# A change to a kernel

A Trainium2 kernel in Tile. Each change is traced through the code before it is run; then its result is given, and at the end why.

## The inputs

From the reference program:

~~~python
D_MODEL = 1024
BATCH = 1
SEQ = 256
DEPTH = 2
GRID_W = 64
CTX_LEN = 256
N_MIXERS = 2
HEAD_DIM = 64
N_HEADS = D_MODEL // HEAD_DIM
A_KV_HEADS = 4
A_GROUPS = N_HEADS // A_KV_HEADS
A_WINDOW = 128
A_BLOCK = 128
A_INNER = N_HEADS * HEAD_DIM
A_KV_DIM = A_KV_HEADS * HEAD_DIM
A_IN_DIM = 2 * A_INNER + 2 * A_KV_DIM
B_KH_MAX = 8
B_KW = 16
B_QW = 16
B_REG_W = 2 * B_KW
B_INNER = N_HEADS * HEAD_DIM
B_IN_DIM = 4 * B_INNER
ROPE_BASE = 10000.0
LN_EPS = 1e-5
NEG_INF = -1e30
DEEPNORM_ALPHA = (2.0 * DEPTH) ** 0.25
DEEPNORM_BETA = (8.0 * DEPTH) ** -0.25
N_LAYERS_A = (DEPTH + 1) // 2
N_LAYERS_B = DEPTH // 2
DEPTH_2 = 1
D_MIX = D_MODEL
D_ATTN = D_MIX // 2
N_HEADS_2 = D_ATTN // HEAD_DIM
D_CONV = D_MIX - D_ATTN
D_IN = 3 * D_ATTN + 2 * D_CONV
CONV_WIDTH = 31
DILATED_BRANCHES = ((128, 1), (512, 4), (2048, 16))
ATTN_BLOCK = 128
N_GROUPS = 4
EXPERTS_PER_GROUP = 8
N_EXPERTS = N_GROUPS * EXPERTS_PER_GROUP
TOP_K_INNER = 2
D_EXPERT = D_MODEL // 2
MOE_BLOCK = 256
def setup_inputs(seed=0):
    out = dict(first_inputs(seed))
    for name, value in second_inputs(seed + 1).items():
        if name != "x":
            out[name + "_2"] = value
    return out
def setup_inputs(seed=0):
    import zlib
    import numpy as np
    out = dict(_drawn_inputs(seed))
    spreads = {}
    factors = {'b_ada': 8.0,
     'a_sink': 8.0,
     'b_rel_bias': 4.073,
     'b_mod_2': 5.274,
     'g_norm1_2': 8.0,
     'conv_b_2': 6.868,
     'conv_ln_g_2': 8.0,
     'conv_ln_b_2': 8.0,
     'g_norm2_2': 4.923,
     'b_router_group_2': 8.0,
     'b_router_expert_2': 8.0}
    for name, (base, spread) in spreads.items():
        noise = np.random.default_rng([zlib.crc32(name.encode()), seed]).standard_normal(out[name].shape)
        drawn = base * np.exp(spread * noise) if base else spread * noise
        out[name] = __import__('jax').numpy.asarray(drawn.astype(out[name].dtype))
    for name, factor in factors.items():
        out[name] = (out[name] * factor).astype(out[name].dtype)
    return out
~~~

## The kernel

This version passes the check below. Parts that the changes do not touch are left out, as marked.

~~~python
import math
from contextlib import ExitStack
import numpy as np
import concourse.bass as bass
import concourse.tile as tile
from concourse import mybir
F32 = mybir.dt.float32
F32R = mybir.dt.float32r
BF = mybir.dt.bfloat16
I32 = mybir.dt.int32
U32 = mybir.dt.uint32
AF = mybir.ActivationFunctionType
OP = mybir.AluOpType
AX = mybir.AxisListType
PSUM = bass.MemoryType.PSUM
DRAM = bass.MemoryType.DRAM
P = 128
D = 1024
KT = 8
T = 256
# ... lines 21 to 23 left out
BIG = 1.0e30
NE = 32
DE = 512
NH2 = 8
DC = 512
CW = 31
# ... lines 30 to 38 stand in the diff
def MARK(nc, name):
    pass
class Net:
    def __init__(self, tc, d, dbg=None):
        self.tc, self.nc, self.d, self.dbg = tc, tc.nc, d, dbg or {}
        self.cut = 5
        self.ahead = 1
        self.fill = []
    def plan(self):
# ... lines 48 to 53 left out
        def ada1(v):
            def f():
                o = self.cp.tile([P, 2, KT], F32, name=f"ada1_{v}")
# ... lines 57 to 104 left out
    def wsplit(self, n):
        nc = self.nc
        while len(self.wsp) < min(n, len(self.wseq)):
# ... lines 108 to 113 left out
            nc.vector.tensor_tensor(lo[:, :c], raw[:, :c], hi[:, :c].bitcast(F32), op=OP.subtract)
            if c < KT:
                nc.gpsimd.tensor_tensor(lo[:, c:], raw[:, c:], hi[:, c:].bitcast(F32), op=OP.subtract)
# ... lines 117 to 134 left out
        ps = self.ps.tile([P, 256], F32, name="mm", bufs=3)
# ... lines 136 to 142 left out
    def vec_fm(self, src, st, bias, outs):
        nc = self.nc
        ps = self.vec(src, st)
        sb = self.sm.tile([P, 256], F32, name="vec_sb", bufs=2)
        nc.scalar.copy(sb, ps)
        pt = self.ps.tile([P, 2, P], F32, name="t", bufs=2)
        for i in range(2):
            nc.tensor.transpose(pt[:, i, :], sb[:, i * P:(i + 1) * P], self.ident)
        v = pt.rearrange("p i (j c) -> p c j i", c=32)
        for r, o in enumerate(outs):
            nc.vector.tensor_tensor(o.rearrange("p (j i) -> p j i", i=2), v[:, r],
                                    bias.rearrange("p (j i) -> p j i", i=2), op=OP.add)
    def vec_row(self, src, st, n, nrow):
        nc = self.nc
        ps = self.vec(src, st)
# ... lines 158 to 161 left out
        sb = self.sm.tile([P, 256], F32, name="vec_sb", bufs=2)
        nc.vector.tensor_tensor(sb, ps, br, op=OP.add)
# ... lines 164 to 167 left out
    def row_tile(self, pool, dr_row, name, bufs=1):
# ... lines 169 to 171 left out
    def softmax(self, st, width, nm, extra):
        nc = self.nc
        l = self.sm.tile([P, 2], F32, name="l", bufs=6)
        nc.scalar.activation(st[:, :width + extra], st[:, :width + extra], AF.Exp, bias=nm, scale=-1.0,
                             accum_out=l[:, 0:1])
        nc.vector.reciprocal(l[:, 1:2], l[:, 0:1])
        nc.vector.tensor_scalar(st[:, :width], st[:, :width], l[:, 1:2], None, op0=OP.mult)
    def gate_sg(self, ps, sg):
        nc = self.nc
        th = self.lp.tile(list(sg.shape), F32, name="th", bufs=1)
        nc.scalar.activation(th, ps, AF.Tanh, scale=0.5)
        nc.vector.scalar_tensor_tensor(sg, th, 1.0, ps, op0=OP.add, op1=OP.mult)
    def run(self):
        tc, nc, d = self.tc, self.nc, self.d
        es = ExitStack()
        with es:
            cp = es.enter_context(tc.tile_pool(name="consts", bufs=1))
            self.sm = es.enter_context(tc.tile_pool(name="small", bufs=1))
            self.dp = es.enter_context(tc.tile_pool(name="dram", bufs=1, space=DRAM))
            self.cp = cp
            with tc.tile_pool(name="wp", bufs=1, side="right") as wp, tc.tile_pool(name="psd", bufs=1, space=PSUM) as ps:
# ... lines 193 to 197 left out
                self.sp = sps.enter_context(tc.tile_pool(name="slab", bufs=1, side="right"))
                ogs = ExitStack()
                ogp = ogs.enter_context(tc.tile_pool(name="oga", bufs=1, side="right"))
                self.layer_a(ogp)
                keep = es.enter_context(tc.tile_pool(name="keep", bufs=1))
                self.h1 = self.x2 = keep.tile([P, 2, D], F32, name="h")
                with tc.tile_pool(name="ub", bufs=1) as ubp:
# ... lines 205 to 208 left out
                with tc.tile_pool(name="c1", bufs=1, side="right") as c1:
                    with tc.tile_pool(name="cw", bufs=1, side="right") as cw, tc.tile_pool(name="slab2", bufs=1, side="right") as sp:
# ... lines 211 to 217 left out
                    self.mp = es.enter_context(tc.tile_pool(name="moe", bufs=1, reuse_waits="tile"))
                    self.ea = es.enter_context(tc.tile_pool(name="ea", bufs=1, reuse_waits="tile"))
                    self.experts()
                    self.load(NA)
                    lg = self.out_c(c1)
            with tc.tile_pool(name="psm", bufs=1, space=PSUM, reuse_waits="tile") as pm:
                with tc.tile_pool(name="eb", bufs=1, side="right", reuse_waits="tile") as eb:
                    self.eb = eb
                    self.load(NA + NB)
                    with tc.tile_pool(name="mw", bufs=1, side="right", reuse_waits="tile") as mw:
                        self.mw = mw
                        with tc.tile_pool(name="route", bufs=1, side="right") as rp:
                            self.route(rp, pm, lg)
                        self.moe(pm)
                with tc.tile_pool(name="fin", bufs=1, side="right", reuse_waits="tile") as fp:
                    self.final(fp, pm)
    def setup(self):
        nc, d, cp = self.nc, self.d, self.cp
        self.ident = cp.tile([P, P], F32, name="ident")
        nc.sync.dma_start(self.ident, d["c_ident"])
        ct = self.wp.tile([P, KT, 3], F32, name="ct")
        nc.sync.dma_start(ct, d["cT"])
        self.bfm = self.wp.tile([P, 96], F32, name="bfm")
        nc.scalar.dma_start(self.bfm, d["bfm"])
        self.sta = self.wp.tile([P, KT, 32], F32, name="sta")
# ... lines 243 to 246 left out
        nc.scalar.activation(th, ct, AF.Tanh, scale=0.5)
# ... lines 248 to 250 left out
    def setup2(self):
        nc, d, cp = self.nc, self.d, self.cp
        self.nsink = self.wp.tile([P, NH], F32, name="nsink")
        nc.sync.dma_start(self.nsink, bass.AP(tensor=d["sink"].tensor, offset=d["sink"].offset, ap=[[0, P], [1, NH]]))
        self.fmv = cp.tile([P, d["fmv"].shape[1]], F32, name="fmv")
        nc.sync.dma_start(self.fmv, d["fmv"])
        self.wr = cp.tile([P, KT, 40], F32, name="wr")
        nc.sync.dma_start(self.wr, d["wr"])
        self.br = cp.tile([P, 40], F32, name="br")
        nc.sync.dma_start(self.br, bass.AP(tensor=d["br"].tensor, offset=d["br"].offset, ap=[[0, P], [1, 40]]))
        self.tri = cp.tile([P, 2, P], F32, name="tri")
        nc.sync.dma_start(self.tri, d["c_tri"])
        self.iota = cp.tile([P, 65], F32, name="iota")
        nc.sync.dma_start(self.iota, d["c_iota"])
    def mod_fm(self, v, one):
        o = self.cp.tile([P, KT], F32, name=f"mod{v}")
# ... lines 267 to 270 left out
    def layer_a(self, ogp):
        tc, nc, d = self.tc, self.nc, self.d
        with ExitStack() as es:
            a1 = es.enter_context(tc.tile_pool(name="a1", bufs=1))
            xp = ExitStack()
            xpool = xp.enter_context(tc.tile_pool(name="xp", bufs=1, reuse_waits="tile"))
# ... lines 277 to 282 left out
            allt = slice(0, 512)
            ss = a1.tile([P, 2, 2, KT], F32, name="scsh")
# ... lines 285 to 298 left out
            for ks in ((0,), (1,), (2, 3), (4, 5), (6, 7)):
# ... lines 300 to 308 left out
                sb = self.sm.tile([P, 256], F32, name="vec_sb", bufs=2)
                nc.scalar.copy(sb[:m, :P], ps[:m])
                pt = self.ps.tile([P, 2, n, 32], F32, name="t", bufs=2)
                nc.tensor.transpose(pt.rearrange("p a k r -> p (a k r)"), sb[:m, :P], self.ident[:m, :m])
                k2 = slice(ks[0], ks[0] + n)
                for a in range(2):
                    nc.vector.tensor_tensor(ss[:, a, :, k2], pt[:, a].rearrange("p k r -> p r k")[:, 0:2],
                                            b1[:, a, None, k2].to_broadcast([P, 2, n]), op=OP.add)
# ... lines 317 to 335 left out
            a3 = es.enter_context(tc.tile_pool(name="a3", bufs=1, reuse_waits="tile"))
# ... lines 337 to 345 left out
            a2 = self.lp = es.enter_context(tc.tile_pool(name="a2", bufs=1, reuse_waits="tile"))
# ... lines 347 to 402 left out
    def att_a(self, j, QS, sg, KH, KL, V, mask, a2):
# ... lines 404 to 406 left out
        for s in range(2):
# ... lines 408 to 410 left out
            for qt in range(2):
                S = self.ps.tile([P, 512], F32, name="s", bufs=2)
# ... lines 413 to 421 left out
                pt = self.ps.tile([P, 4, P], F32, name="t", bufs=2)
# ... lines 423 to 426 left out
            S = self.ps.tile([P, 2, 256], F32, name="s", bufs=2)
            pt = self.ps.tile([P, 2, 256], F32, name="t", bufs=2)
# ... lines 429 to 456 left out
        nc.vector.tensor_tensor(yg, y, gate, op=OP.mult)
        nc.vector.scalar_tensor_tensor(out, h, ALPHA, yg, op0=OP.mult, op1=OP.add)
        nc.vector.bn_stats(stats[:, c, :], out)
    def rsqrt(self, v, sc, eps, w, name="rs", tiles=None):
        nc = self.nc
        e = nc.vector
        a, y, t = tiles or [self.sm.tile([P, w], F32, name=f"{name}_{n}", bufs=2) for n in "ayt"]
        e.tensor_scalar(a, v, sc, eps, op0=OP.mult, op1=OP.add)
        nc.vector.tensor_scalar(t.bitcast(I32), a.bitcast(I32), 1, None, op0=OP.arith_shift_right)
        nc.vector.tensor_scalar(y.bitcast(I32), t.bitcast(I32), -1.0, 1597463007.0, op0=OP.mult, op1=OP.add)
        for _ in range(3):
            e.tensor_tensor(t, y, y, op=OP.mult)
            e.scalar_tensor_tensor(t, t, -0.5, a, op0=OP.mult, op1=OP.mult)
            e.scalar_tensor_tensor(y, t, 1.5, y, op0=OP.add, op1=OP.mult)
        return y
    def ln_norm(self, t, stats):
# ... lines 473 to 475 left out
        rs = self.rsqrt(mv[:, 1:2], 1.0, 1e-5, 1)
        nc.vector.tensor_scalar(t, t, mv[:, 0:1], rs, op0=OP.subtract, op1=OP.mult)
    def to_u(self, src, sc, bi, uhi, ulo, c0, pool, buf=("uf", 3)):
        nc = self.nc
        for k2 in range(4):
            pt = self.ps.tile([P, 2, 256], F32, name="t", bufs=2)
# ... lines 482 to 498 left out
        nc.vector.tensor_tensor(c, c, sh, op=OP.add)
        return a, c
    def out_a(self, ubp, ogp):
# ... lines 502 to 507 left out
        sh, sc = self.mod["a", 0], self.mod["a", 1]
        fm = self.fmv
        ab = [self.mod_ab(fm[:, 0:8], fm[:, 16:24], sc[:, r], sh[:, r], f"mb{r}") for r in range(2)]
        with tc.tile_pool(name="o1", bufs=1, side="right") as o1:
# ... lines 512 to 542 left out
    def q_dup(self, ps, qf, QD, scale=0.125):
# ... lines 544 to 558 left out
    def layer_b(self):
# ... lines 560 to 562 left out
        with ExitStack() as es:
# ... lines 564 to 566 left out
            with tc.tile_pool(name="b2", bufs=1, side="right") as b2:
                self.lp = b2
                bias = [b2.tile([P, 2, 512], F32, name=f"bias{i}") for i in range(2)]
                for t in bias:
                    nc.gpsimd.memset(t[:, :, 256:], 0.0)
                for G in range(4):
# ... lines 573 to 605 left out
                    for m in range(2):
# ... lines 607 to 610 left out
                        for s in range(2):
# ... lines 612 to 615 left out
                            for qt in range(2):
                                S = self.ps.tile([P, 512], F32, name="s", bufs=2)
# ... lines 618 to 620 left out
                                st = b2.tile([P, 512], F32, name="st", bufs=4)
                                nm = self.sm.tile([P, 1], F32, name="nm", bufs=6)
                                nc.vector.tensor_tensor_reduce(st, S, bt[:, qt, :], -1.0, BIG, OP.add, OP.min, nm)
                                self.softmax(st, 512, nm, 0)
                                pt = self.ps.tile([P, 4, P], F32, name="t", bufs=2)
                                for kt in range(4):
                                    nc.tensor.transpose(pt[:, kt, :], st[:, kt * P:kt * P + P], self.ident)
                                nc.scalar.copy(PT[s][:, :, qt * P:qt * P + P], pt)
# ... lines 629 to 634 left out
                        og = b2.tile([P, 256], F32, name="og", bufs=2)
                        nc.vector.tensor_tensor(og, O, sg[:, m], op=OP.mult)
                        nc.scalar.copy(oghi[:, j, :], og)
                        nc.gpsimd.tensor_tensor(oglo[:, j, :], og, oghi[:, j, :].bitcast(F32), op=OP.subtract)
            MARK(nc, "B.out")
            with tc.tile_pool(name="b3", bufs=1, side="right") as b3:
                gate = self.row_tile(b3, self.row[1][0], "gate")
                lng = self.row_tile(b3, d["lnrow"][2], "lng")
                lnb = self.row_tile(b3, d["lnrow"][3], "lnb")
                st = [self.sm.tile([P, 4, 6], F32, name=f"st{t}", bufs=1) for t in range(2)]
                for c in range(4):
                    w = self.split("wb_out", c)
                    cs = slice(c * 256, c * 256 + 256)
                    for t in range(2):
                        y = self.ps.tile([P, 256], F32, name="mm", bufs=3)
                        self.mm3(y, (oghi, oglo), w, slice(t * P, t * P + P), slice(0, 256))
                        self.ln_part(y, gate[:, cs], self.h1[:, t, cs], self.x2[:, t, cs], st[t], c)
                mv = self.sm.tile([P, 2, 2], F32, name="mv2")
                for t in range(2):
                    nc.vector.bn_aggr(mv[:, t], st[t])
                rs = self.rsqrt(mv[:, :, 1], 1.0, 1e-5, 2, "rms")
                for t in range(2):
                    x2 = self.x2[:, t, :]
                    nc.vector.scalar_tensor_tensor(x2, x2, mv[:, t, 0:1], lng, op0=OP.subtract, op1=OP.mult)
                for t in range(2):
                    x2 = self.x2[:, t, :]
                    nc.vector.scalar_tensor_tensor(x2, x2, rs[:, t:t + 1], lnb, op0=OP.mult, op1=OP.add)
                self.dump("x2", self.x2)
    def block_c(self, c1):
        tc, nc, d = self.tc, self.nc, self.d
        fm, cp = self.fmv, self.cp
        x2 = self.x2
# ... lines 667 to 675 left out
        with tc.tile_pool(name="c2", bufs=1) as c2:
            cu = c2.tile([P, 4, CW - 1 + T], F32, name="cu")
            xn = c2.tile([P, 2, D], F32, name="xn")
            acc, sq = (xn[:, i].rearrange("p (j t) -> p j t", t=T) for i in range(2))
            ones = c2.tile([P, P], F32, name="ones")
            rsb = [c2.tile([P, T], F32, name=f"crs{i}") for i in range(3)]
            uhi = c2.tile([P, KT, 256], F32R, name="uchi")
            ulo = c2.tile([P, KT, 256], F32R, name="uclo")
            self.rms_rows(x2, xn)
            a1 = cp.tile([P, KT], F32, name="a1c")
            nc.vector.tensor_tensor(a1, gn1, mod[1], op=OP.mult)
            self.to_u([xn[:, 0], xn[:, 1]], a1, mod[0], uhi, ulo, 0, c2, ("stc", 4))
            self.filler()
            u = (uhi, ulo)
            allt = slice(0, 256)
            MARK(nc, "C.conv")
            nc.gpsimd.memset(cu[:, :, :CW - 1], 0.0)
            cwh = cp.tile([P, 4, CW], F32, name="cwh")
            nc.vector.tensor_scalar(cwh, cw, 0.5, None, op0=OP.mult)
            for c in range(2):
                wa = self.split("wc_in", 6 + c)
                pa = self.ps.tile([P, 2, 256], F32, name="mm", bufs=3)
                for m in range(2):
                    self.mm3(pa[:, m], wa, u, slice(m * P, m * P + P), allt)
                wb = self.split("wc_in", 8 + c)
                pb = self.ps.tile([P, 2, 256], F32, name="mm", bufs=3)
                for m in range(2):
                    self.mm3(pb[:, m], wb, u, slice(m * P, m * P + P), allt)
# ... lines 704 to 713 stand in the diff
                            ct = c2.tile([P, T], F32, name="ctap", bufs=3)
                            nc.gpsimd.tensor_scalar(ct, x, cwh[:, j, w:w + 1], 0.0, op0=OP.mult, op1=OP.add)
                            nc.gpsimd.tensor_tensor(a, a, ct, op=OP.add)
                    elif w == 0:
                        nc.vector.tensor_scalar(a, x, cwh[:, j, 0:1], cb[:, j:j + 1], op0=OP.mult, op1=OP.add)
                    else:
                        nc.vector.scalar_tensor_tensor(a, x, cwh[:, j, w:w + 1], a, op0=OP.mult, op1=OP.add)
# ... lines 721 to 723 left out
            V = c2.tile([P, 2, 512], F32, name="Vc")
            for c in range(2):
                w = self.split("wc_in", 2 + c)
                ps = self.ps.tile([P, 2, 256], F32, name="mm", bufs=3)
                for m in range(2):
                    self.mm3(ps[:, m], w, u, slice(m * P, m * P + P), allt)
                KS = c2.tile([P, 2, 2, 256], F32R, name="KSc", bufs=2)
# ... lines 731 to 733 left out
                for t in range(2):
                    self.mm3(ps[:, t], u, w, slice(t * P, t * P + P), slice(0, 256))
# ... lines 736 to 738 left out
                for m in range(2):
                    self.mm3(ps[:, m], w, u, slice(m * P, m * P + P), allt)
                QD = c2.tile([P, 2, 2, 2, 256], F32R, name="QDc", bufs=1)
                self.q_dup(ps, c2.tile([P, 2, 256], F32, name="cth", bufs=1), QD)
                for m in (2 * c, 2 * c + 1):
                    PT = [None, None]
                    for s in range(2):
                        h = 2 * m + s
                        bt = c2.tile([P, 2, 256], F32, name="btc", bufs=2)
                        nc.sync.dma_start(bt, d["c_dil"][h])
                        PT[s] = c2.tile([P, 3, P], F32, name="PTc", bufs=4)
                        pt = self.ps.tile([P, 3, P], F32, name="t", bufs=2)
                        S = self.ps.tile([P, 2, 256], F32, name="s", bufs=2)
                        for qt in range(2):
                            for part in range(2):
                                nc.tensor.matmul(S[:, qt], QD[:, part, s, m % 2, qt * P:qt * P + P], KS[:, s, m % 2, :],
                                                 start=part == 0, stop=part == 1)
                        for qt in range(2):
                            n = P + qt * P
                            st = c2.tile([P, 256], F32, name="stc", bufs=4)
                            nm = self.sm.tile([P, 1], F32, name="nm", bufs=6)
                            nc.vector.tensor_tensor_reduce(st[:, :n], S[:, qt, :n], bt[:, qt, :n], -1.0, BIG,
                                                           OP.add, OP.min, nm)
                            self.softmax(st, n, nm, 0)
                            for kt in range(qt + 1):
                                nc.tensor.transpose(pt[:, qt + kt, :], st[:, kt * P:kt * P + P], self.ident)
                        nc.scalar.copy(PT[s], pt)
# ... lines 766 to 769 left out
                    for s in range(2):
                        v = slice((2 * m + s) * 64, (2 * m + s) * 64 + 64)
# ... lines 772 to 774 left out
                                         skip_group_check=True)
                    nc.scalar.copy(mhi[:, m, :], O)
                    nc.vector.tensor_tensor(mlo[:, m, :], O, mhi[:, m, :].bitcast(F32), op=OP.subtract)
                    if c and m < 3:
                        self.filler(2)
                        self.bias_c(c1)
# ... lines 781 to 786 stand in the diff
            for j in range(4):
                nc.tensor.matmul(mu, ones, acc[:, j], start=j == 0, stop=j == 3)
            for j in range(4):
                nc.vector.tensor_tensor(acc[:, j], acc[:, j], mu, op=OP.subtract)
                nc.scalar.activation(sq[:, j], acc[:, j], AF.Square)
            var = self.ps.tile([P, 256], F32, name="mm", bufs=3)
            for j in range(4):
                nc.tensor.matmul(var, ones, sq[:, j], start=j == 0, stop=j == 3)
            rs = self.rsqrt(var, 1.0, 1e-6, T, tiles=rsb)
            for j in range(4):
                nc.vector.tensor_tensor(acc[:, j], acc[:, j], rs, op=OP.mult)
                nc.scalar.activation(acc[:, j], acc[:, j], AF.Identity, bias=cbb[:, j:j + 1], scale=cg[:, j:j + 1])
                nc.scalar.activation(sq[:, j], acc[:, j], AF.Tanh, scale=0.5)
                nc.vector.scalar_tensor_tensor(acc[:, j], sq[:, j], 1.0, acc[:, j], op0=OP.add, op1=OP.mult)
                nc.scalar.mul(mhi[:, 4 + j, :], acc[:, j], 0.5)
                nc.vector.scalar_tensor_tensor(mlo[:, 4 + j, :], acc[:, j], 0.5, mhi[:, 4 + j, :].bitcast(F32),
                                               op0=OP.mult, op1=OP.subtract)
            self.dump("mix", mhi.bitcast(F32))
    def bias_c(self, c1):
        nc = self.nc
        self.a2 = self.cp.tile([P, KT], F32, name="a2c")
        nc.vector.tensor_tensor(self.a2, self.fmv[:, 40:48], self.mod[4], op=OP.mult)
        self.b2 = self.mod[3]
        bw = c1.tile([P, KT, 40], F32, name="bw")
        nc.vector.tensor_tensor(bw, self.wr, self.b2[:, :, None].to_broadcast([P, KT, 40]), op=OP.mult)
        pb = self.ps.tile([P, 40], F32, name="mm", bufs=3)
        for k in range(KT):
            nc.tensor.matmul(pb, self.tri[:, 1], bw[:, k, :], start=k == 0, stop=k == KT - 1)
        self.rb = c1.tile([P, 40], F32, name="rb")
        nc.vector.tensor_tensor(self.rb, pb, self.br, op=OP.add)
    def out_c(self, c1):
        nc, d = self.nc, self.d
        x2 = self.x2
        MARK(nc, "C.out")
        gate = self.row_tile(c1, self.row[2][0], "gate")
        sq = c1.tile([P, 2, 4], F32, name="sq")
        lp = [self.ps.tile([P, 40], F32, name="s", bufs=2) for t in range(2)]
        for c in range(4):
            w = self.split("wc_out", c)
            cc = slice(c * 256, c * 256 + 256)
            for t in range(2):
                y = self.ps.tile([P, 256], F32, name="mm", bufs=3)
                self.mm3(y, self.mix, w, slice(t * P, t * P + P), slice(0, 256), (4, 5, 6, 7, 0, 1, 2, 3))
                yg = self.sm.tile([P, 256], F32, name="vec_sb", bufs=2)
                nc.vector.tensor_tensor(yg, y, gate[:, cc], op=OP.mult)
                nc.vector.tensor_tensor(x2[:, t, cc], x2[:, t, cc], yg, op=OP.add)
                junk = c1.tile([P, 256], F32, name="junk", bufs=1)
                nc.scalar.activation(junk, x2[:, t, cc], AF.Square, accum_out=sq[:, t, c:c + 1])
            pt = self.ps.tile([P, 2, 256], F32, name="t", bufs=2)
            for t in range(2):
                for i in range(2):
                    k = 2 * c + i
                    nc.tensor.transpose(pt[:, i, t * P:t * P + P], x2[:, t, k * P:k * P + P], self.ident)
            for i in range(2):
                k = 2 * c + i
                h2T = c1.tile([P, 256], F32, name="h2T", bufs=2)
                nc.scalar.activation(h2T, pt[:, i, :], AF.Copy, scale=self.a2[:, k:k + 1])
                for t in range(2):
                    nc.tensor.matmul(lp[t], h2T[:, t * P:t * P + P], self.wr[:, k, :], start=k == 0, stop=k == KT - 1)
# ... lines 846 to 852 stand in the diff
        nc.vector.memset(lg[:, :, 36:], -3.0e38)
        return lg
    def rms_rows(self, x, out):
        nc = self.nc
        ss = self.sm.tile([P, 2], F32, name="ss", bufs=2)
        for t in range(2):
            nc.scalar.activation(out[:, t, :], x[:, t, :], AF.Square, accum_out=ss[:, t:t + 1])
        rs = self.rsqrt(ss, 1.0 / D, 1e-6, 2, "rms")
        for t in range(2):
            nc.vector.tensor_scalar(out[:, t, :], x[:, t, :], rs[:, t:t + 1], None, op0=OP.mult)
# ... lines 863 to 871 stand in the diff
        sv = rp.tile([P, 8, 2], F32, name="sv")
        ge = rp.tile([P, 2, 4], F32, name="ge")
        oh = rp.tile([P, 2, 4], F32, name="oh")
        em = rp.tile([P, 2, 4, 8], F32, name="em")
        E = rp.tile([P, 2, 2, 32], F32, name="E")
        for t in range(2):
# ... lines 878 to 881 left out
        for t in range(2):
            nc.scalar.activation(ge[:, t], lg[:, t, 32:36], AF.Exp, bias=sv[:, 0, t:t + 1], scale=1.0,
                                 accum_out=sv[:, 1, t:t + 1])
        nc.vector.tensor_tensor(oh, iota[:, None, 0:4].to_broadcast([P, 2, 4]), idf[:, 0, :, 0:1].to_broadcast([P, 2, 4]),
                                op=OP.is_equal)
        nc.vector.tensor_scalar(oh, oh, BIG, -BIG, op0=OP.mult, op1=OP.add)
        nc.vector.tensor_tensor(em, lg[:, :, 0:32].rearrange("p t (g e) -> p t g e", e=8),
                                oh[:, :, :, None].to_broadcast([P, 2, 4, 8]), op=OP.add)
# ... lines 890 to 893 left out
        nc.vector.tensor_tensor(sv[:, 2], top[:, 1, :, 1], top[:, 1, :, 0], op=OP.subtract)
        nc.scalar.activation(sv[:, 3], sv[:, 2], AF.Exp)
        nc.vector.scalar_tensor_tensor(sv[:, 4], sv[:, 3], 1.0, sv[:, 1], op0=OP.add, op1=OP.mult)
        nc.vector.reciprocal(sv[:, 5], sv[:, 4])
        nc.vector.tensor_tensor(sv[:, 6], sv[:, 5], sv[:, 3], op=OP.mult)
        for j in range(2):
            nc.vector.tensor_tensor(E[:, j], iota[:, None, 0:32].to_broadcast([P, 2, 32]),
# ... lines 901 to 910 stand in the diff
        nc.vector.tensor_tensor(W, E[:, 0], E[:, 1], op=OP.add)
        pp = ps.tile([P, 3, 32], F32, name="pp", tag="x")
        nc.tensor.matmul(pp[:, 0], tri[:, 0], M[:, 0], start=True, stop=True)
        nc.tensor.matmul(pp[:, 1], tri[:, 1], M[:, 0], start=True, stop=False)
        nc.tensor.matmul(pp[:, 1], tri[:, 0], M[:, 1], start=False, stop=True)
        nc.tensor.matmul(pp[:, 2], tri[:, 1], M[:, 0], start=True, stop=False)
        nc.tensor.matmul(pp[:, 2], tri[:, 1], M[:, 1], start=False, stop=True)
        self.pm = self.mp.tile([P, 2, 32], F32, name="pm")
        nc.vector.scalar_tensor_tensor(self.pm, pp[:, :2], 1.0, M, op0=OP.add, op1=OP.mult)
        self.W = W
        cf = rp.tile([P, 33], F32, name="cf")
        nc.vector.tensor_copy(cf[:, :32], pp[:, 2])
        nc.vector.reduce_max(cf[:, 32:33], cf[:, :32], axis=AX.X)
# ... lines 924 to 930 stand in the diff
            with tc.tile_pool(name="ov", bufs=1, side="right") as op:
# ... lines 932 to 961 stand in the diff
            nc.sync.dma_start(w, src[bass.ds(e, 1), :, i * 512:i * 512 + 512].rearrange("o p c -> p (o c)"))
            return w
        A = {}
        for n, src in (("G", d["wg"]), ("U", d["wu"])):
            A[n] = [ps.tile([P, 512], F32, name=f"o{n}{g}", tag={"G0": "G", "G1": "U", "U0": "acc0", "U1": "acc1"}[f"{n}{g}"]) for g in range(2)]
            for k in range(KT):
                w = piece(src, k)
                for g in range(2):
                    nc.tensor.matmul(A[n][g], X[:, k, g * P:g * P + P], w, start=k == 0, stop=k == KT - 1)
        hT, ST, ws = [], [], []
        for g in range(2):
            h = op.tile([P, 512], F32, name="oh")
            nc.scalar.activation(h, A["G"][g], AF.Tanh, scale=0.5)
            nc.vector.scalar_tensor_tensor(h, h, 1.0, A["G"][g], op0=OP.add, op1=OP.mult)
            nc.vector.scalar_tensor_tensor(h, h, 0.5, A["U"][g], op0=OP.mult, op1=OP.mult)
            t_ = op.tile([P, 4, P], F32, name=f"ohT{g}")
            for f in range(4):
                pt = ps.tile([P, 256], F32, name="ox", tag="x")
                nc.tensor.transpose(pt[:, :P], h[:, f * P:f * P + P], self.ident)
                nc.scalar.copy(t_[:, f, :], pt[:, :P])
            hT.append(t_)
            pt = ps.tile([P, 256], F32, name="ox", tag="x")
            for t in range(2):
                nc.tensor.transpose(pt[:, t * P:t * P + P], SW[:, t, g * P:g * P + P], self.ident)
            s_ = op.tile([P, 256], F32, name=f"oST{g}")
            nc.vector.tensor_scalar(s_, pt, 0.0, None, op0=OP.is_gt)
            w_ = op.tile([P, 1], F32, name=f"ows{g}")
            nc.vector.reduce_sum(w_, pt, axis=AX.X)
            ST.append(s_)
            ws.append(w_)
        for c in range(2):
            Y = [ps.tile([P, 512], F32, name=f"oY{g}", tag="GU"[g]) for g in range(2)]
            for f in range(4):
                w = piece(d["wd"], 4 * c + f)
                for g in range(2):
                    nc.tensor.matmul(Y[g], hT[g][:, f, :], w, start=f == 0, stop=f == 3)
            yw = []
            for g in range(2):
                y = op.tile([P, 512], F32, name=f"oy{g}")
                nc.vector.tensor_scalar(y, Y[g], ws[g], None, op0=OP.mult)
                yw.append(y)
            for t in range(2):
                q = ps.tile([P, 512], F32, name=f"oQ{t}", tag=f"acc{t}")
                for g in range(2):
                    nc.tensor.matmul(q, ST[g][:, t * P:t * P + P], yw[g], start=g == 0, stop=g == 1)
# ... lines 1007 to 1024 stand in the diff
            else:
                nc.sync.dma_start(t, d[key[0]][key[1], :, key[2] * 2048:key[2] * 2048 + 2048])
            self.ew[key] = t
    def moe(self, ps):
        tc, nc, d = self.tc, self.nc, self.d
        MARK(nc, "moe")
        mp = self.mw
# ... lines 1032 to 1063 stand in the diff
            nc.vector.reduce_sum(w, pt, axis=AX.XY)
            return ST, w
        for p in range(NE // 2):
            es = (2 * p, 2 * p + 1)
# ... lines 1068 to 1086 stand in the diff
            nc.vector.scalar_tensor_tensor(th, th, 0.5, U, op0=OP.mult, op1=OP.mult)
            pt = ps.tile([P, 4, P], F32, name="x", tag="x")
            for f in range(4):
                nc.tensor.transpose(pt[:, f, :], th[:, f * P:f * P + P], self.ident)
            hT = mp.tile([P, 4, P], F32, name="hT", bufs=1)
            nc.scalar.copy(hT, pt)
            wd = [[self.ew["wd", e, h].rearrange("p (f c) -> p f c", c=512) for h in range(2)] for e in es]
            last = p == NE // 2 - 1
            for c in range(2):
                Y = ps.tile([P, 512], F32, name="Y", tag="U" if last and c else "Y")
                for f in range(4):
                    for s in range(2):
                        nc.tensor.matmul(Y[64 * s:64 * s + 64, :], hT[:, f, 64 * s:64 * s + 64],
                                         wd[s][c][:, f, :], start=f == 0, stop=f == 3)
                yhi = mp.tile([P, 512], F32R, name="yhi", bufs=2)
                ylo = mp.tile([P, 512], F32R, name="ylo", bufs=2)
                nc.scalar.activation(yhi, Y, AF.Copy, scale=ws)
                nc.vector.scalar_tensor_tensor(ylo, Y, ws, yhi.bitcast(F32), op0=OP.mult, op1=OP.subtract)
                for t in range(2):
                    for i, y in enumerate((yhi, ylo)):
                        nc.tensor.matmul(acc[t][:, c, :], ST[:, t, :], y, start=p == 0 and i == 0,
                                         stop=last and i == 1, skip_group_check=True)
                if last:
# ... lines 1110 to 1136 stand in the diff
            nc.sync.dma_start(d["out"][t * P:t * P + P, :], z[:, t, :])
def _consts():
    f = np.float32
    ident = np.eye(P, dtype=f)
    perm = np.zeros((P, P), f)
    for i in range(P):
        perm[i, i ^ 16] = 1.0
    t = np.arange(T)
# ... lines 1145 to 1149 left out
    cos, sin = np.cos(ang).astype(f).T, (np.sin(ang).astype(f) * sgn).T
# ... lines 1151 to 1155 left out
    dil = np.zeros((NH2, P, 2, T), f)
    for qt in range(2):
        dt = qt * P + np.arange(P)[:, None] - np.arange(T)[None]
# ... lines 1159 to 1162 left out
    tri = np.stack([np.triu(np.ones((P, P), f), 1), np.ones((P, P), f)], 1)
    iota = np.tile(np.arange(65).astype(f), (P, 1))
    return {"c_dil": dil, "c_tri": tri, "c_iota": iota, "c_ident": ident, "c_perm": perm, "c_rope": rope, "c_maska": maska}
# ... lines 1166 to 1171 left out
def _fm(v):
    return v.reshape(-1, P).T
def _layout(i):
    a = {}
    xc = np.concatenate([i["x"][0], i["ctx"][0]], 0)
    a["xT"] = xc.T.reshape(KT, P, 512).transpose(1, 0, 2)
    a["xtok"] = xc.reshape(4, P, D)
    cc = np.stack([i["c"][0], i["c_ctx"], i["c_2"][0]], 1)
    a["cT"] = cc.reshape(KT, P, 3).transpose(1, 0, 2)
# ... lines 1181 to 1188 left out
    a["fmv"] = np.concatenate([_fm(i["ln_g"][0]), _fm(i["ln_g"][1]), _fm(i["ln_b"][0]), _fm(i["ln_b"][1]),
                               _fm(i["g_norm1_2"][0]), _fm(i["g_norm2_2"][0]), _fm(i["conv_b_2"][0]),
                               _fm(i["conv_ln_g_2"][0]), _fm(i["conv_ln_b_2"][0]),
                               i["conv_w_2"][0].T.reshape(4, P, CW).transpose(1, 0, 2).reshape(P, 4 * CW)], 1)
# ... lines 1193 to 1197 left out
    r, c = np.arange(T) // 64, np.arange(T) % 64
    dr, dc = r[None] - r[:, None] + 7, c[None] - c[:, None] + 15
    c0 = np.clip(c - 8, 0, 48)
    seen = (c[None] >= c0[:, None]) & (c[None] < c0[:, None] + 16)
    rb = i["b_rel_bias"][0][:, dr, np.clip(dc, 0, 30)]
    a["bias"] = np.where(seen[None], rb, np.float32(-BIG)).reshape(NH, 2, P, T)
# ... lines 1204 to 1206 left out
    wr = np.concatenate([i["w_router_expert_2"][0], i["w_router_group_2"][0], np.zeros((D, 4), np.float32)], 1)
    a["wr"] = wr.reshape(KT, P, 40).transpose(1, 0, 2)
    a["br"] = np.concatenate([i["b_router_expert_2"], i["b_router_group_2"], np.zeros((1, 4), np.float32)], 1)
    for n, k in (("wg", "w_exp_gate_2"), ("wu", "w_exp_up_2"), ("wd", "w_exp_down_2")):
        w = i[k][0]
        w = w.reshape(NE, -1, P, w.shape[2] // 512, 512)
        a[n] = w.transpose(0, 2, 3, 1, 4).reshape(NE, P, 4096)
# ... lines 1214 to 1230 left out
~~~

## The check

Each version is built for the chip and then run in the instruction-level simulator with its race detector on. The run must end, and the outputs must be finite and agree with the reference within bounds. A version can fail by a data race, a semaphore race, a deadlock, NaN or inf, wrong values, a read of memory that it has not written, or a refusal by the build. The simulator fills memory that was never written with NaN and refuses most reads of bytes that still belong to an earlier tile. Tile gives a tile its slot at its first write; tiles of one tag take their slots in the order in which the code first writes them, while other ready work may be reordered; a deadlock over slots is found when the kernel is built.

## Change 1, to the kernel above

~~~diff
--- before.py
+++ after.py
@@ -30,9 +30,10 @@
 NWB = 34
 NWC = 44
 TAPS = 24
+SPLIT = 15
 CUTC = 8
-NA = 12
-NB = 6
+NA = 14
+NB = 7
 def _bc(ap, shape, part=True):
     n = ap.shape[-1]
     return bass.AP(tensor=ap.tensor, offset=ap.offset, ap=[[0, P], [1, n]])
@@ -704,10 +705,16 @@
                 th = c2.tile([P, 2, 256], F32, name="cth", bufs=1)
                 nc.scalar.activation(th, pb, AF.Tanh, scale=0.5)
                 nc.vector.scalar_tensor_tensor(cu[:, 2 * c:2 * c + 2, CW - 1:], th, 1.0, pa, op0=OP.add, op1=OP.mult)
+            acc3 = c2.tile([P, T], F32, name="acc3")
             def tap(j, w):
                 def f():
                     x, a = cu[:, j, w:w + T], acc[:, j]
-                    if j % 2:
+                    if j == 3 and w >= SPLIT:
+                        if w == SPLIT:
+                            nc.vector.tensor_scalar(acc3, x, cwh[:, j, w:w + 1], None, op0=OP.mult)
+                        else:
+                            nc.vector.scalar_tensor_tensor(acc3, x, cwh[:, j, w:w + 1], acc3, op0=OP.mult, op1=OP.add)
+                    elif j % 2:
                         if w == 0:
                             nc.gpsimd.tensor_scalar(a, x, cwh[:, j, 0:1], cb[:, j:j + 1], op0=OP.mult, op1=OP.add)
                         else:
@@ -781,6 +788,7 @@
                         self.filler()
             for f in taps:
                 f()
+            nc.vector.tensor_tensor(acc[:, 3], acc[:, 3], acc3, op=OP.add)
             MARK(nc, "C.cln")
             nc.gpsimd.memset(ones, 1.0 / DC)
             mu = self.ps.tile([P, 256], F32, name="mm", bufs=3)
@@ -846,7 +854,7 @@
         self.dump("x3", x2)
         ss = self.sm.tile([P, 2], F32, name="ss", bufs=2)
         nc.vector.reduce_sum(ss, sq, axis=AX.X)
-        self.rs3 = self.rsqrt(ss, 1.0 / D, 1e-6, 2, "rms")
+        self.rs3 = self.rsqrt(ss, 1.0 / D, 1e-6, 2, tiles=[self.cp.tile([P, 2], F32, name=f"rs3{n}") for n in "ayt"])
         lg = self.cp.tile([P, 2, 40], F32, name="lgs")
         for t in range(2):
             nc.vector.scalar_tensor_tensor(lg[:, t], lp[t], self.rs3[:, t:t + 1], self.rb, op0=OP.mult, op1=OP.add)
@@ -863,9 +871,7 @@
     def route(self, rp, ps, lg):
         tc, nc, d = self.tc, self.nc, self.d
         MARK(nc, "route")
-        x3, rs, iota, tri = self.x2, self.rs3, self.iota, self.tri
-        self.xhi = self.mp.tile([P, 2, D], F32R, name="xhi")
-        self.xlo = self.mp.tile([P, 2, D], F32R, name="xlo")
+        iota, tri = self.iota, self.tri
         top = rp.tile([P, 2, 2, 8], F32, name="top")
         idx = rp.tile([P, 2, 2, 8], U32, name="idx")
         idf = rp.tile([P, 2, 2, 8], F32, name="idf")
@@ -901,10 +907,6 @@
                                     idf[:, 1, :, j:j + 1].to_broadcast([P, 2, 32]), op=OP.is_equal)
         M = rp.tile([P, 2, 32], F32, name="M")
         nc.vector.tensor_tensor(M, E[:, 0], E[:, 1], op=OP.add)
-        for t in range(2):
-            nc.scalar.activation(self.xhi[:, t, :], x3[:, t, :], AF.Copy, scale=rs[:, t:t + 1])
-            nc.vector.scalar_tensor_tensor(self.xlo[:, t, :], x3[:, t, :], rs[:, t:t + 1], self.xhi[:, t, :].bitcast(F32),
-                                           op0=OP.mult, op1=OP.subtract)
         W = self.mp.tile([P, 2, 32], F32, name="W")
         for j in range(2):
             nc.vector.tensor_tensor(E[:, j], E[:, j], sv[:, 5 + j, :, None].to_broadcast([P, 2, 32]), op=OP.mult)
@@ -924,7 +926,7 @@
         self.cnt = self.mp.tile([P, 33], I32, name="cnt")
         nc.vector.tensor_copy(self.cnt, cf)
         self.dump("pm", self.pm); self.dump("W", self.W)
-    def overflow(self, fp, ps, gate):
+    def overflow(self, fp, ps, gate, gf, x4, z, sq):
         tc, nc, d = self.tc, self.nc, self.d
         most = nc.values_load(self.cnt[0:1, 32:33], min_val=0, max_val=T)
         with tc.If(most > 64):
@@ -932,30 +934,30 @@
                 with tc.For_i(0, NE, 1) as e:
                     ce = nc.values_load(self.cnt[0:1, bass.ds(e, 1)], min_val=0, max_val=T)
                     with tc.If(ce > 64):
-                        self.overflow_expert(e, op, ps, gate)
-    def overflow_expert(self, e, op, ps, gate):
+                        self.overflow_expert(e, op, ps, gate, x4)
+                for c in range(2):
+                    self.squares(fp, x4, z, sq, gf, c)
+    def overflow_expert(self, e, op, ps, gate, x4):
         tc, nc, d = self.tc, self.nc, self.d
         x3 = self.x2
+        rs = self.rs3
         pm = op.tile([P, 2, 2], F32, name="opm")
         nc.vector.tensor_scalar(pm[:, 0, :], self.pm[:, :, bass.ds(e, 1)].rearrange("p t o -> p (t o)"), 1.0, None, op0=OP.mult)
         nc.vector.tensor_scalar(pm[:, 1, :], self.W[:, :, bass.ds(e, 1)].rearrange("p t o -> p (t o)"), 1.0, None, op0=OP.mult)
-        S = op.tile([P, 2, 256], F32R, name="oS")
+        S = op.tile([P, 2, 256], F32, name="oS")
         SW = op.tile([P, 2, 256], F32, name="oSW")
         for b in range(4):
             sh = op.tile([P, 2], F32, name="osh")
             nc.vector.tensor_scalar(sh, pm[:, 0, :], -64.0 * (b + 1), None, op0=OP.add)
             for t in range(2):
-                nc.vector.tensor_scalar(S[:, t, b * 64:b * 64 + 64], self.iota[:, 1:65], sh[:, t:t + 1], None, op0=OP.is_equal)
-        for t in range(2):
-            nc.vector.tensor_scalar(SW[:, t, :], S[:, t, :].bitcast(F32), pm[:, 1, t:t + 1], None, op0=OP.mult)
+                cols = slice(b * 64, b * 64 + 64)
+                for o, v in ((S, rs[:, t:t + 1]), (SW, pm[:, 1, t:t + 1])):
+                    nc.vector.tensor_scalar(o[:, t, cols], self.iota[:, 1:65], sh[:, t:t + 1], v, op0=OP.is_equal, op1=OP.mult)
         X = op.tile([P, KT, 256], F32, name="oX")
         for k in range(KT):
             p = ps.tile([P, 256], F32, name="ox", tag="x")
-            n = 0
             for t in range(2):
-                for part in (self.xhi, self.xlo):
-                    nc.tensor.matmul(p, part[:, t, k * P:k * P + P], S[:, t, :], start=n == 0, stop=n == 3)
-                    n += 1
+                nc.tensor.matmul(p, x3[:, t, k * P:k * P + P], S[:, t, :], start=t == 0, stop=t == 1)
             nc.scalar.activation(X[:, k, :], p, AF.Identity, bias=self.b2[:, k:k + 1], scale=self.a2[:, k:k + 1])
         def piece(src, i):
             w = op.tile([P, 512], F32, name="ow", bufs=2)
@@ -1007,18 +1009,20 @@
                 cc = slice(c * 512, c * 512 + 512)
                 z = op.tile([P, 512], F32, name="oz")
                 nc.vector.tensor_tensor(z, q, gate[:, cc], op=OP.mult)
-                nc.vector.tensor_tensor(x3[:, t, cc], x3[:, t, cc], z, op=OP.add)
+                nc.vector.tensor_tensor(x4[:, t, cc], x4[:, t, cc], z, op=OP.add)
     def experts(self):
         d = self.d
         self.eseq = [(n, 2 * p + s, h) for p in range(NE // 2) for n in ("wg", "wu", "wd") for h in range(2) for s in range(2)]
         self.eseq.insert(len(self.eseq) - 6, ("rows", 0, 0))
         self.ew = {}
+    def slot(self, i):
+        pool, b = (self.ea, NA) if i % (NA + NB) < NA else (self.eb, NB)
+        return pool.tile([P, 2048], F32, name="ew", bufs=b)
     def load(self, n):
         nc, d = self.nc, self.d
         for i in range(len(self.ew), min(n, len(self.eseq))):
             key = self.eseq[i]
-            pool, b = (self.ea, NA) if i % (NA + NB) < NA else (self.eb, NB)
-            t = pool.tile([P, 2048], F32, name="ew", bufs=b)
+            t = self.slot(i)
             if key[0] == "rows":
                 for j, r in enumerate((self.row[3][0], d["lnrow"][4])):
                     nc.sync.dma_start(t[:, j * D:j * D + D], bass.AP(tensor=r.tensor, offset=r.offset, ap=[[0, P], [1, D]]))
@@ -1032,32 +1036,36 @@
         acc = [ps.tile([P, 2, 512], F32, name=f"acc{t}", tag=f"acc{t}") for t in range(2)]
         XT = {}
         SE = {}
-        def dispatch(q):
-            S = mp.tile([P, 2, 4, 64], F32R, name="Sel", bufs=1)
-            SW = mp.tile([P, 2, 4, 64], F32, name="SelW", bufs=1)
-            e = slice(4 * q, 4 * q + 4)
-            for t in range(2):
-                nc.vector.tensor_tensor(S[:, t], self.iota[:, None, 1:65].to_broadcast([P, 4, 64]),
-                                        self.pm[:, t, e, None].to_broadcast([P, 4, 64]), op=OP.is_equal)
-                nc.gpsimd.tensor_tensor(SW[:, t], S[:, t].bitcast(F32),
-                                        self.W[:, t, e, None].to_broadcast([P, 4, 64]), op=OP.mult)
-            SE[q] = SW
-            X = mp.tile([P, KT, 256], F32, name="XT", bufs=1)
-            for k in range(KT):
-                p = ps.tile([P, 256], F32, name="x", tag="Y" if k % 2 else "x")
-                n = 0
+        def dispatch(p):
+            S = mp.tile([P, 2, P], F32, name="Sel", bufs=1)
+            SW = mp.tile([P, 2, P], F32, name="SelW", bufs=1)
+            for o, v, e in ((S, [self.rs3[:, t:t + 1] for t in range(2)], nc.vector), (SW, None, nc.vector)):
                 for t in range(2):
-                    for part in (self.xhi, self.xlo):
-                        nc.tensor.matmul(p, part[:, t, k * P:k * P + P], S[:, t], start=n == 0, stop=n == 3)
-                        n += 1
-                nc.scalar.activation(X[:, k, :], p, AF.Identity, bias=self.b2[:, k:k + 1], scale=self.a2[:, k:k + 1])
-            XT[q] = X
+                    for i in range(2):
+                        j = 2 * p + i
+                        e.tensor_scalar(o[:, t, 64 * i:64 * i + 64], self.iota[:, 1:65], self.pm[:, t, j:j + 1],
+                                        v[t] if v else self.W[:, t, j:j + 1], op0=OP.is_equal, op1=OP.mult)
+            SE[p] = SW
+            X = mp.tile([P, KT, P], F32, name="XT", bufs=1)
+            for h in range(2):
+                q = ps.tile([P, 4, P], F32, name="x", tag="xY"[h])
+                for k in range(4):
+                    kk = slice((4 * h + k) * P, (4 * h + k) * P + P)
+                    for t in range(2):
+                        nc.tensor.matmul(q[:, k], self.x2[:, t, kk], S[:, t], start=t == 0, stop=t == 1)
+                for k in range(4):
+                    j = 4 * h + k
+                    a, b = self.a2[:, j:j + 1], self.b2[:, j:j + 1]
+                    if h:
+                        nc.vector.tensor_scalar(X[:, j], q[:, k], a, b, op0=OP.mult, op1=OP.add)
+                    else:
+                        nc.scalar.activation(X[:, j], q[:, k], AF.Identity, bias=b, scale=a)
+            XT[p] = X
         def select(p):
-            SW = SE[p // 2]
-            e = slice(p % 2 * 2, p % 2 * 2 + 2)
+            SW = SE[p]
             pt = ps.tile([P, 2, P], F32, name="x", tag="x")
             for t in range(2):
-                nc.tensor.transpose(pt[:, t, :], SW[:, t, e, :].rearrange("p a b -> p (a b)"), self.ident)
+                nc.tensor.transpose(pt[:, t, :], SW[:, t, :], self.ident)
             ST = mp.tile([P, 2, P], F32R, name="ST", bufs=2)
             nc.vector.tensor_scalar(ST, pt, 0.0, None, op0=OP.is_gt)
             w = mp.tile([P, 1], F32, name="ws", bufs=2)
@@ -1068,19 +1076,18 @@
             self.load(12 * p + 12 + (p == NE // 2 - 1))
             if p == 0:
                 dispatch(0)
-            X = XT[p // 2]
-            c0 = p % 2 * P
+            X = XT[p]
             G = ps.tile([P, 512], F32, name="G", tag="G")
             U = ps.tile([P, 512], F32, name="U", tag="U")
-            ST, ws = select(p)
             for n, o in (("wg", G), ("wu", U)):
                 w = [[self.ew[n, e, h].rearrange("p (k f) -> p k f", f=DE) for h in range(2)] for e in es]
                 for k in range(KT):
                     for s in range(2):
-                        nc.tensor.matmul(o[64 * s:64 * s + 64, :], X[:, k, c0 + 64 * s:c0 + 64 * s + 64], w[s][k // 4][:, k % 4, :],
+                        nc.tensor.matmul(o[64 * s:64 * s + 64, :], X[:, k, 64 * s:64 * s + 64], w[s][k // 4][:, k % 4, :],
                                          start=k == 0, stop=k == KT - 1)
-            if p % 2 and p // 2 + 1 < NE // 4:
-                dispatch(p // 2 + 1)
+            ST, ws = select(p)
+            if p + 1 < NE // 2:
+                dispatch(p + 1)
             th = mp.tile([P, 512], F32, name="eth", bufs=1)
             nc.scalar.activation(th, G, AF.Tanh, scale=0.5)
             nc.vector.scalar_tensor_tensor(th, th, 1.0, G, op0=OP.add, op1=OP.mult)
@@ -1110,27 +1117,34 @@
                     self.residual(acc, c)
     def residual(self, acc, c):
         nc, x3 = self.nc, self.x2
-        gate = self.ew["rows", 0, 0][:, :D]
+        if c == 0:
+            n = len(self.ew)
+            self.x4, self.z = (self.slot(n + i).rearrange("p (t d) -> p t d", t=2) for i in range(2))
+            self.fsq = self.cp.tile([P, 2, 2], F32, name="fsq")
+        rows = self.ew["rows", 0, 0]
         cc = slice(c * 512, c * 512 + 512)
         for t in range(2):
             mo = self.mw.tile([P, 512], F32, name="yhi", bufs=2)
-            nc.vector.tensor_tensor(mo, acc[t][:, c, :], gate[:, cc], op=OP.mult)
-            nc.vector.tensor_tensor(x3[:, t, cc], x3[:, t, cc], mo, op=OP.add)
+            nc.vector.tensor_tensor(mo, acc[t][:, c, :], rows[:, cc], op=OP.mult)
+            nc.vector.tensor_tensor(self.x4[:, t, cc], x3[:, t, cc], mo, op=OP.add)
+        self.squares(self.mw, self.x4, self.z, self.fsq, rows[:, D:], c)
+    def squares(self, pool, x4, z, sq, gf, c):
+        nc = self.nc
+        cc = slice(c * 512, c * 512 + 512)
+        for t in range(2):
+            junk = pool.tile([P, 512], F32, name="eth", bufs=1)
+            nc.scalar.activation(junk, x4[:, t, cc], AF.Square, accum_out=sq[:, t, c:c + 1])
+        for t in range(2):
+            nc.vector.tensor_tensor(z[:, t, cc], x4[:, t, cc], gf[:, cc], op=OP.mult)
     def final(self, fp, ps):
         nc, d = self.nc, self.d
         MARK(nc, "final")
-        x3 = self.x2
         rows = self.ew["rows", 0, 0]
-        gate, gf = rows[:, :D], rows[:, D:]
-        mo = fp.tile([P, 2, D], F32, name="mo")
-        z = fp.tile([P, 2, D], F32, name="z")
-        ss = fp.tile([P, 2], F32, name="fss")
-        self.overflow(fp, ps, gate)
-        for t in range(2):
-            nc.scalar.activation(mo[:, t, :], x3[:, t, :], AF.Square, accum_out=ss[:, t:t + 1])
+        x4, z = self.x4, self.z
+        self.overflow(fp, ps, rows[:, :D], rows[:, D:], x4, z, self.fsq)
+        ss = self.sm.tile([P, 2], F32, name="ss", bufs=2)
+        nc.vector.tensor_tensor(ss, self.fsq[:, :, 0], self.fsq[:, :, 1], op=OP.add)
         rs = self.rsqrt(ss, 1.0 / D, 1e-6, 2, "rms")
-        for t in range(2):
-            nc.vector.tensor_tensor(z[:, t, :], x3[:, t, :], gf, op=OP.mult)
         nc.vector.tensor_scalar(z[:, 0, :], z[:, 0, :], rs[:, 0:1], None, op0=OP.mult)
         nc.scalar.activation(z[:, 1, :], z[:, 1, :], AF.Copy, scale=rs[:, 1:2])
         for t in range(2):
~~~

### Trace

1. Hunks in order.
- Constants: SPLIT=15, NA 12 to 14, NB 6 to 7.
- block_c: new `acc3` [P,256] F32 in c2; column j=3 taps w>=15 move from gpsimd to vector; one add after the taps.
- out_c: the `rsqrt` tiles for `rs3` move from `sm` (bufs=2) to `cp`.
- route: `xhi` and `xlo` removed.
- overflow: takes gf, x4, z, sq; adds `squares`; S becomes F32 scaled by `rs`; x4 is accumulated.
- experts/load: `slot(i)` factored out.
- dispatch: per pair, S and SW [P,2,128], X [P,8,128], PSUM tags x and Y; `select` moves after the G/U matmuls.
- residual: writes x4 and z in `ew` slots; squares use tag eth.
- final: reads x4, z, fsq.

2. Taps. At w=15, `tensor_scalar(acc3, x, ...)` writes before w=16..30 accumulate, provided the tap list is ascending per column; its construction is left out. Gpsimd keeps w=0..14 for j=3, with w=0 carrying cb. After `for f in taps: f()`, `acc[:, 3] + acc3` completes the sum ahead of the `mu` matmul. All operands are SBUF F32, and Tile orders gpsimd against vector. All 31 terms appear once.

3. `rs3`. `tiles=[...]` supplies a, y, t, and rsqrt returns y, the tile rs3y in cp. Nothing else shares that name, so dispatch for all 16 pairs can read it. A two-buffer `sm` tile could have been reused in final; that route is gone.

4. Dispatch at p=0. For i=0,1, `o[:, t, 64*i:64*i+64]` receives (iota==pm)*rs, or *W. Both pointer scalars are F32 [P,1], which matches the shared dtype rule for scalars. pm is 0 for unselected rows and iota[1:65] starts at 1, so those give 0. The product x2*rs formerly entered as xhi+xlo; now F32 x2 meets F32 S. Same mathematics. No reader of `xhi` or `xlo` remains in the printed code.

5. PSUM. q [P,4,128] F32 is 2048 bytes, one bank. Each k runs t=0 with start and t=1 with stop before the next k starts. The Trainium skill's PSUM page says first_mm clears bits, not data, so a finished k keeps its values. Tags G, U, x, Y take four banks and acc0, acc1 take two each: 8.

6. Single buffers. Middle trip p=7: G/U matmuls read XT[7], `select(7)` reads SE[7], then `dispatch(8)` writes Sel, SelW and XT again. Every reader of the old tile stands earlier in the code. At p=15 `p + 1 < 16` is false. At p=0 dispatch(0) precedes use. Tag x goes select, dispatch, hT transposes, in turn. ST and ws have bufs=2. No cycle here.

7. Weight ring. eseq has 16*12=192 keys, and the row insert makes 193, with `rows` at 186. Period is now 21. load(14) fills ea, load(21) fills eb. At p=1, load(24) needs the slots of tiles 0..2, read at p=0. At p=15, load(193) brings in all the rest. These loads do not block.

8. x4 and z. n=193: 193%21=4 and 194%21=5, both below 14, so both are in ea. Their slots held tiles 172 and 173, which belong to p=14 (168..179) and have been read. ea is entered on the outer `es`, so it lives through final. In residual c=0 both columns t are written for cc 0:512, and c=1 writes 512:1024. fsq[:, t, c] is written for both c. Sound.

9. Where does `rows` live? Old ring: 186%18=6, below 12, so ea. New ring: 186%21=18, not below 14, so `self.eb`. The run body closes `with tc.tile_pool(name="eb"...)` before opening `fin`. Does anything touch rows afterwards? final executes `rows = self.ew["rows", 0, 0]` and passes `rows[:, :D], rows[:, D:]` to overflow. overflow_expert has `nc.vector.tensor_tensor(z, q, gate[:, cc], op=OP.mult)`, and the new `squares(fp, ...)` reads `gf[:, cc]`. Both are traced whether or not the runtime branch is taken. So a tile of a closed pool is read.

10. Are those bytes reused? eb is 7*8=56 KiB on the right side. fin and ov stand on the right once eb is gone. eth takes 2 KiB. ov takes oS 2, oSW 2, oX 8, ow 4 (two buffers), oh 2, ohT 4, oST 2, oy 4 and oz 2, about 30 KiB. rows is the fifth eb slot, covering either 16..24 KiB or 32..40 KiB from the outer end, according to direction. The 32 KiB or so of fin plus ov covers the first span fully; in the second, only small tiles might touch it. Overlap is likely.

11. Consequence. A tile's release depends on all its accessors, and these now include the gate multiply and the gf multiply inside the If. ov tiles on the rows bytes, such as oX or ow, must wait for that release. The gate multiply needs q, which needs yw, hT and X from ov. So release waits for the multiply and the multiply waits for a tile that waits for release. The If is scheduled as one unit, which does not loosen this. If the release were instead taken at pool exit, an executed overflow would read another tile's data; whether any expert exceeds 64 is not printed. The builder might alternatively refuse the late access outright.

12. Space. ea and eb grow by 24 KiB. xhi/xlo free 16, XT frees 4, Sel and SelW free 2. Net is about +2 KiB plus small cp tiles. With `wsplit` buffers and the consts left out, the total cannot be formed.

13. Remaining operands. `eth` via mw keeps its 2 KiB. mo under tag yhi is the same size. The F32 `squares` output z is SBUF times SBUF. After overflow, squares overwrites fsq and z, so they follow x4. Fine.

14. Weighing: dispatch, taps and x4 hold. The fault is rows moving from ea to eb because 186%21=18, while final still names it after eb closes. The forecast is a release cycle found at the build, with stale bytes or a refusal as alternatives, and a pass if the untaken branch hides it.

Verdict before the run: it deadlocks (chance of passing: 24 in 100).

### Result

The version deadlocked.

~~~text
DeadlockException: Deadlock detected!
  line 1242, in kernel: nc, arrays = _build(inputs)
  line 1237, in _build: with tile.TileContext(nc, schedule_with_timeline_sim=True) as tc:
~~~

## Trying a fix

Steps 9 to 11 found it: the `DeadlockException`, raised from `_build` at lines 1242 and 1237, fits the release cycle of `rows`, 186 % 21 = 18, in `eb`. `rows` must outlive `eb`. Index 189, 189 % 21 = 0, puts it in `ea` and keeps both pool sizes.

~~~diff
--- before.py
+++ after.py
@@ -1014,5 +1014,5 @@
         d = self.d
         self.eseq = [(n, 2 * p + s, h) for p in range(NE // 2) for n in ("wg", "wu", "wd") for h in range(2) for s in range(2)]
-        self.eseq.insert(len(self.eseq) - 6, ("rows", 0, 0))
+        self.eseq.insert(len(self.eseq) - 3, ("rows", 0, 0))
         self.ew = {}
     def slot(self, i):
~~~

Nothing used in `final` lies in `eb` any more, so `fin` and `ov` wait only for finished work. `rows` takes the slot of tile 168, read at p=14; `x4` and `z` still take 193 and 194, both in `ea`. `load(193)` still issues every tile before the residual. Space is unchanged. Remaining risks are the `eth` tile first written inside the `If` and a hidden fault in the rewritten dispatch. Chance of passing: 84 in 100.

The patched version passed the check.

The run confirms that `rows` in `eb` blocked the build and that no second fault failed this check. It does not name the tiles of the cycle, and the patched version was not run on a chip. The patch cures the fault, keeps the whole change and loads `rows` three places later. Three weight tiles thereby move one place earlier, and one of them, `("wd", 30, 0)`, goes from index 189 in `ea` to 188 in `eb`; it is read before `eb` closes. "raised from `_build` at lines 1242 and 1237" is wrong: 1242 is in `kernel`. "`rows` must outlive `eb`" is too strong: `eb` could stay open through `final`, if space allows.

## Why change 1 failed

The rule is Tile's: a tile is released only after all its accessors, and a later tile on its bytes waits for that release. Once the pool is closed, later pools may take those bytes, and if the last read itself needs a tile placed on them, neither can go first. Before the change 186 % 18 = 6, below 12, put `rows` in `ea`, which stays open on the outer `es`. That protected the same late reads. Which tile of `fin` or `ov` meets `rows` is not printed.

On a chip. The build stops while the instructions are being ordered, so no program exists and nothing reaches a chip.

The trace in hindsight. The forecast was right, and by the real cause. Steps 9 and 11 decided it, and both hold. Recounted and agreeing: 193 % 21 = 4, 8 PSUM banks, the fifth `eb` slot of 56 KiB, about 30 KiB in `ov`, and a net growth of about 2 KiB. Step 3 was wrong that `final` could have reused the buffer of `rs3` in `sm`: in the printed code its `rms` tiles come next after those of `out_c`, so with two buffers they would take the other one. Step 2 rested on the left-out tap list, step 12 on left-out buffers, and step 10 left the address direction open, so its overlap stayed an estimate. The deadlock, and its absence once `rows` had moved to `ea`, settle step 11's doubt between a cycle, stale bytes and a refusal in favour of the cycle. The patched version passed with the taps, dispatch and `x4` as the change wrote them.

To carry over. When a change alters the buffer counts of a ring split over two pools, recompute which pool each long-lived entry falls in, and check that the pool is still open at that entry's last traced read, reads inside an `If` included. If it is not, look for a later pool on the closed pool's bytes with a tile that this read depends on: by default every tile of such a pool waits for all users of the closed pool, this read included, so the two deadlock.
